# A change to a kernel

A Trainium2 kernel in raw Bass. Each change is traced through the code before it is run; then its result is given, and at the end why.

## The inputs

From the reference program:

~~~python
D_MODEL = 1024
BATCH = 1
SEQ = 4096
DEPTH = 1
DEC_BATCH = 1
DEC_SEQ = 64
PAST_LEN = 512
CHUNK = 64
GROUP_W = D_MODEL // 4
D_MIX = 4 * GROUP_W
N_SPLITS = 11
IN_COLS = N_SPLITS * GROUP_W
CONV_A_W = 3
CONV_B_W = 31
POOL_WINDOWS = (2, 4, 8, 16)
POOL_GROUPS = len(POOL_WINDOWS)
POOL_CH = GROUP_W // POOL_GROUPS
POOL_HIST = max(POOL_WINDOWS) - 1
N_MEM = 256
MEM_HEADS = 4
MEM_HEAD_DIM = GROUP_W // MEM_HEADS
EPS = 1e-6
kernel_name = 'hymba_conv_pool_memory_streaming_encoder'
_drawn_inputs = setup_inputs
def setup_inputs(seed: int = 0) -> dict:
    key = jax.random.key(seed)
    ks = jax.random.split(key, 24)
    f = jnp.float32
    nrm = lambda k, shape, scale: jax.random.normal(k, shape, f) * scale
    return {
        'x_prompt': nrm(ks[0], (BATCH, SEQ, D_MODEL), 1.0),
        'x_sample': nrm(ks[1], (DEC_BATCH, DEC_SEQ, D_MODEL), 1.0),
        'mem_prompt': nrm(ks[2], (BATCH, N_MEM, D_MODEL), 1.0),
        'state_conv_a': nrm(ks[3], (DEPTH, DEC_BATCH, CONV_A_W - 1, GROUP_W), 1.0),
        'state_conv_b': nrm(ks[4], (DEPTH, DEC_BATCH, CONV_B_W - 1, GROUP_W), 1.0),
        'state_pool': nrm(ks[5], (DEPTH, DEC_BATCH, POOL_HIST, GROUP_W), 1.0),
        'cache_mem_k': nrm(ks[6], (DEPTH, DEC_BATCH, N_MEM, MEM_HEADS, MEM_HEAD_DIM), 1.0),
        'cache_mem_v': nrm(ks[7], (DEPTH, DEC_BATCH, N_MEM, MEM_HEADS, MEM_HEAD_DIM), 1.0),
        'norm_g': 1.0 + nrm(ks[8], (DEPTH, D_MODEL), 0.05),
        'w_in': nrm(ks[9], (DEPTH, D_MODEL, IN_COLS), D_MODEL ** -0.5),
        'conv_a_w': nrm(ks[10], (DEPTH, CONV_A_W, GROUP_W), CONV_A_W ** -0.5),
        'conv_b_w': nrm(ks[11], (DEPTH, CONV_B_W, GROUP_W), CONV_B_W ** -0.5),
        'conv_b_bias': nrm(ks[12], (DEPTH, GROUP_W), 0.02),
        'ln_b_g': 1.0 + nrm(ks[13], (DEPTH, GROUP_W), 0.05),
        'ln_b_b': nrm(ks[14], (DEPTH, GROUP_W), 0.02),
        'pool_w': nrm(ks[15], (DEPTH, POOL_GROUPS, POOL_CH, POOL_CH), POOL_CH ** -0.5),
        'pool_bias': nrm(ks[16], (DEPTH, GROUP_W), 0.02),
        'pool_scale': 1.0 + nrm(ks[17], (DEPTH, GROUP_W), 0.1),
        'mem_norm_g': 1.0 + nrm(ks[18], (DEPTH, D_MODEL), 0.05),
        'w_mem_k': nrm(ks[19], (DEPTH, D_MODEL, GROUP_W), D_MODEL ** -0.5),
        'w_mem_v': nrm(ks[20], (DEPTH, D_MODEL, GROUP_W), D_MODEL ** -0.5),
        'w_out': nrm(ks[21], (DEPTH, D_MIX, D_MODEL), D_MIX ** -0.5),
        'final_norm_g': 1.0 + nrm(ks[22], (D_MODEL,), 0.05),
    }
def setup_inputs(seed=0):
    import zlib
    import numpy as np
    out = dict(_drawn_inputs(seed))
    spreads = {}
    factors = {'state_pool': 2.917,
     'conv_b_bias': 8.0,
     'ln_b_g': 5.349,
     'ln_b_b': 21.346,
     'pool_bias': 8.0,
     'state_conv_a': 2.729,
     'cache_mem_k': 3.6,
     'cache_mem_v': 2.778,
     'pool_scale': 3.488}
    for name, (base, spread) in spreads.items():
        noise = np.random.default_rng([zlib.crc32(name.encode()), seed]).standard_normal(out[name].shape)
        drawn = base * np.exp(spread * noise) if base else spread * noise
        out[name] = __import__('jax').numpy.asarray(drawn.astype(out[name].dtype))
    for name, factor in factors.items():
        out[name] = (out[name] * factor).astype(out[name].dtype)
    return out
~~~

## The kernel

This version passes the check below. Parts that the changes do not touch are left out, as marked.

~~~python
from contextlib import ExitStack
import concourse.bass as bass
from concourse import mybir
F32 = mybir.dt.float32
F32R = mybir.dt.float32r
F16 = mybir.dt.float16
BF16 = mybir.dt.bfloat16
I32 = mybir.dt.int32
ACT = mybir.ActivationFunctionType
ALU = mybir.AluOpType
AX = mybir.AxisListType
P = 128
D = 1024
KT = D // P
GW = 256
CT = GW // P
# ... lines 17 to 20 left out
CHUNKS = SEQ // N
LAST = CHUNKS - 1
TA, TB, HP = 3, 31, 15
HA, HB = TA - 1, TB - 1
HEADS, HD, NMEM = 4, 64, 256
PAIRS, MT = HEADS // 2, NMEM // P
WINDOWS = (2, 4, 8, 16)
EPS = 1e-6
HALF = 512
# ... lines 30 to 32 left out
SLOTS = ["b_a", "b_v", "x_q", "c_u", "a_c", "a_x", "a_b", "a_g", "mix", "b_g", "zf", "c_g", "x_g",
         "zb", "t0", "t1", "t2", "t3"]
# ... lines 35 to 39 left out
    FIRST += [f"w{_n + AHEAD}"] if _n + AHEAD < NG else []
FIRST += ["zb", "n0", "n1", "n2", "n3"]
NFIRST = len(FIRST)
# ... lines 43 to 49 stand in the diff
MAGIC = 0x5F3759DF
NEWTON = 3
RSQRT = 4 + 2 * NEWTON
# ... lines 53 to 56 left out
def encoder_program(nc, x_prompt, x_sample, mem_prompt, state_conv_a, state_conv_b, state_pool,
# ... lines 58 to 62 left out
    with ctx:
        def sb(name, shape, dt=F32):
            return ctx.enter_context(nc.sbuf_tensor(name, shape, dt))
        def sem(name):
# ... lines 67 to 76 stand in the diff
        y_lo = sb("y_lo", [P, KT, N], F32R)
        xb = sb("xb", [P, D])
        ob = sb("ob", [P, 2, D])
        kt_hi = sb("kt_hi", [P, PAIRS, NMEM], F32R)
        kt_lo = sb("kt_lo", [P, PAIRS, NMEM], F32R)
        v_hi = sb("v_hi", [P, MT, PAIRS, 3 * HD], F32R)
        v_lo = sb("v_lo", [P, MT, PAIRS, 3 * HD], F32R)
        probs = sb("probs", [P, 2, 2, NMEM])
        kv = probs[:, :, :, :].rearrange("p b h m -> p b (h m)")
        pt_hi = sb("pt_hi", [P, 2, MT, N], F32R)
        pt_lo = sb("pt_lo", [P, 2, MT, N], F32R)
# ... lines 88 to 93 left out
        gate = sb("gate", [P, 3, CT, N])
        dq_hi = sb("dq_hi", [P, CT, N], F32R)
        dq_lo = sb("dq_lo", [P, CT, N], F32R)
# ... lines 97 to 113 stand in the diff
        tiny = sb("tiny", [P, CT])
        w_sq = sb("w_sq", [P, FT])
        w_exp = sb("w_exp", [P, FT])
# ... lines 117 to 129 left out
        U = [ctx.enter_context(nc.psum_tensor(f"u{b}", [P, HALF], F32)) for b in range(3)]
        sps = ctx.enter_context(nc.psum_tensor("sps", [P, 2, HALF], F32))
        qps = ctx.enter_context(nc.psum_tensor("qps", [P, 2, HALF], F32))
        ops = ctx.enter_context(nc.psum_tensor("ops", [P, HALF], F32))
# ... lines 134 to 137 left out
            def at(self, i, k):
                return i * self.per + k
        def signal(name, per=1):
            return Signal(name, per)
        def needed(value):
            return type(value) is not int or value > 0
        c_in, ident_ok, consts_ok, ctr, cev, pw_in, pw_ok = (
            signal(n) for n in ("c_in", "ident_ok", "consts_ok", "ctr", "cev", "pw_in", "pw_ok"))
        ramp_s, zero_ok, gf_in = signal("ramp_s"), signal("zero_ok"), signal("gf_in")
        mt_ready = signal("mt_ready")
        first_in = [signal(f"first_in{j}") for j in range(4)]
        w_in_ok = [signal(f"w_in_ok{g}") for g in range(NG)]
        gx_in, gm_in, gsq_ok, gx_ok, tiny_ok = (signal(n) for n in ("gx_in", "gm_in", "gsq_ok", "gx_ok", "tiny_ok"))
        wsq_ok, wscl_ok, whi_ok, wlo_ok = (signal(n) for n in ("wsq_ok", "wscl_ok", "whi_ok", "wlo_ok"))
        kw_in = [signal(f"kw_in{b}") for b in range(4)]
        mn_hi, mn_lo, kw_hi, kw_lo, kvp, kv_ok, kv_in, ktp, kt_h, kt_l, v_h, v_l = (
            signal(n) for n in ("mn_hi", "mn_lo", "kw_hi", "kw_lo", "kvp", "kv_ok", "kv_in", "ktp",
                                "kt_h", "kt_l", "v_h", "v_l"))
        st_in, stp, st_ok, stored_st = (signal(n) for n in ("st_in", "stp", "st_ok", "stored_st"))
        x_in = signal("x_in", 32)
        x_sq, x_v, x_scaled = signal("x_sq", 2), signal("x_v", 2 * RSQRT), signal("x_scaled", 2)
        h_hi_ok, h_lo_ok = signal("h_hi_ok", 4), signal("h_lo_ok", 4)
        u_ready = signal("u_ready", len(SLOTS))
        s_ready, pt_ready, pv_ready, o_piece = signal("s_ready", 2), signal("pt_ready", 2), signal("pv_ready", 2), signal("o_piece", PIECES)
        hist_ok, sig_ok, glu_ok, conv_step = signal("hist_ok", 3), signal("sig_ok"), signal("glu_ok"), signal("conv_step", 2 * TB)
        bn_s, ln_v, zt_ok, zs_ok, bg_ok, yb_ok = (
            signal("bn_s", 2), signal("ln_v", RSQRT + 2 * NEWTON), signal("zt_ok"),
            signal("zs_ok"), signal("bg_ok"), signal("yb_ok"))
        ac_ok, va_ok, conv_a, ag_ok, ya_ok = signal("ac_ok"), signal("va_ok"), signal("conv_a", 4 * CT), signal("ag_ok"), signal("ya_ok")
        cu_ok, win_ok, d_ok, d_hi, d_lo, mix_ok, cg_ok, yc_ok = (
            signal("cu_ok"), signal("win_ok", 4), signal("d_ok"), signal("d_hi"), signal("d_lo"),
            signal("mix_ok"), signal("cg_ok"), signal("yc_ok"))
        q_hi, q_lo, nmax_ok, exp_ok, rcp_ok, p_ok = (
# ... lines 171 to 178 stand in the diff
            if type(i) is int and i == 0:
                n = FIRST.index(name)
                return n + 1, U[n % 3]
            k = SLOTS.index(name)
            if type(i) is int and i == CHUNKS:
                return NFIRST + len(SLOTS) * (CHUNKS - 1) - 2 + k + 1, U[(NFIRST - 2 + k) % 3]
            return (i - 1) * len(SLOTS) + NFIRST + k + 1, U[(NFIRST + k) % 3]
        EMPTIED = {"b_a": (sig_ok, 1), "b_v": (glu_ok, 1), "x_q": (q_lo, 1), "c_u": (cu_ok, 1),
                   "a_c": (ac_ok, 1), "a_x": (va_ok, 1), "a_b": (conv_a, 4 * CT), "a_g": (ag_ok, 1),
                   "mix": (mix_ok, 1), "b_g": (bg_ok, 1), "zf": (zt_ok, 1), "c_g": (cg_ok, 1),
                   "x_g": (xg_ok, 1), "zb": (zs_ok, 1)}
        EMPTIED |= {f"w{g}": (wscl_ok, 3 * g + 1) for g in range(NG)}
        def emptied(i, name):
            if type(i) is int and i == 0:
# ... lines 193 to 198 left out
            else:
                k = SLOTS.index(name)
                order = SLOTS[:-2] if type(i) is int and i == CHUNKS else SLOTS
# ... lines 202 to 213 left out
        w_out_v = w_out[0].rearrange("(k p) (h c) -> h k p c", p=P, c=HALF)
        def pos(name):
            return ORDER.index(name) * CT
# ... lines 217 to 223 stand in the diff
            return w_raw(j).rearrange("p k c -> p (k c)")
        block = ctx.enter_context(nc.Block())
        @block.sync
        def _(sp):
# ... lines 228 to 230 left out
            def load_memory_weights(k):
                if k >= 4:
                    sp.wait_ge(kw_lo.sem, k - 3)
                sp.dma_start(raw[:, k % 4, 0:GW], w_mem_k[0, k * P:(k + 1) * P, :]).then_inc(kw_in[k % 4].sem, 16)
                sp.dma_start(raw[:, k % 4, GW:2 * GW], w_mem_v[0, k * P:(k + 1) * P, :]).then_inc(kw_in[k % 4].sem, 16)
# ... lines 236 to 245 left out
            sp.dma_start(gm[:, :], mem_norm_g[0].partition_broadcast(P)).then_inc(gm_in.sem, 16)
            load_split(2)
            load_split(3)
            sp.wait_ge(u_ready.sem, FIRST.index("t1") + 1)
# ... lines 250 to 262 left out
            for k in range(4, KT):
                load_memory_weights(k)
            sp.wait_ge(kw_lo.sem, KT)
            load_split(NG - 1)
            sp.wait_ge(kv_ok.sem, 2)
            for dst, off in ((new_k, 0), (new_v, GW)):
                sp.dma_start(dst[0, 0].rearrange("(t p) h d -> p t (h d)", p=P), kv[:, :, off:off + GW]).then_inc(kv_in.sem, 16)
            def store_states(k, outs):
                sp.wait_ge(st_ok.sem, 2 * k + 2)
                (a, b, c) = outs
# ... lines 273 to 296 stand in the diff
                            sp.dma_start(kv_s[:, :, off:off + GW], src[0, 0].rearrange("(t p) h d -> p t (h d)", p=P)).then_inc(kv_in.sem, 16)
                        sp.dma_start(z[0:HB, 0, :], state_conv_b[0, 0]).then_inc(st_in.sem, 16)
                        sp.dma_start(z[0:HP, 1, :], state_pool[0, 0]).then_inc(st_in.sem, 16)
                        sp.dma_start(yc[0:HA, 1, :], state_conv_a[0, 0]).then_inc(st_in.sem, 16)
                    if q == 8 and x_next is not None:
# ... lines 302 to 307 stand in the diff
                if type(i) is int and i >= LAST:
                    store_states(i - LAST, ((new_a_p, new_b_p, new_c_p), (new_a_s, new_b_s, new_c_s))[i - LAST])
# ... lines 310 to 312 left out
            def prompt_chunk(i, here, nxt, after):
                sync_chunk(i, N, [x_prompt[0, bass.ds(h, P), :] for h in here], [y_prompt[0, bass.ds(h, P), :] for h in here],
# ... lines 315 to 320 stand in the diff
            prompt_chunk(LAST - 1, [(LAST - 1) * N, (LAST - 1) * N + P], LAST * N + P, None)
            prompt_chunk(LAST, [LAST * N, LAST * N + P], None, None)
# ... lines 323 to 328 left out
        def _(pe):
            def three(out, a_hi, a_lo, b_hi, b_lo, first, last):
                nc.tensor.matmul(out, a_hi, b_hi, start=first, stop=False)
                nc.tensor.matmul(out, a_hi, b_lo, start=False, stop=False)
                return nc.tensor.matmul(out, a_lo, b_hi, start=False, stop=last)
            def transposes(i, names, j, rows=xb):
                m = j[1]
                pe.wait_ge(x_scaled.sem, j[0] + 1)
                for h, name in enumerate(names):
# ... lines 338 to 340 left out
                    _, bank = slot(i, name)
# ... lines 342 to 344 left out
                    ins.then_inc(u_ready.sem, 1)
            def weight_sums(g):
# ... lines 347 to 349 left out
                _, bank = slot(0, f"w{g}")
                nc.tensor.matmul(bank[:, 0:CT], ones[:, :], tiny[:, :], start=True, stop=False)
                pe.wait_ge(wsq_ok.sem, CT * (g + 1))
                nc.tensor.matmul(bank[:, 0:CT], ones[:, :], w_sq[:, CT * g:CT * g + CT], start=False,
                                 stop=True).then_inc(u_ready.sem, 1)
            def project(i, n, name):
# ... lines 356 to 358 left out
                _, bank = slot(i, name)
                if name == ORDER[0]:
                    pe.wait_ge(h_lo_ok.sem, h_lo_ok.at(i, 4 if n == N else 2))
                for c in range(CT):
                    if type(i) is int and i == 0:
# ... lines 364 to 368 left out
                ins.then_inc(u_ready.sem, 1)
            def scores(i, n, p):
                nt = len(tiles(n))
                if p == 0:
                    pe.wait_ge(q_lo.sem, q_lo.at(i, 1))
                    if not (type(i) is int and i == 0):
                        pe.wait_ge(r_ok.sem, r_ok.at(i, -2))
# ... lines 376 to 385 left out
            def probs_t(i, n, p):
                nt = len(tiles(n))
                if p == 0:
                    if not (type(i) is int and i == 0):
                        pe.wait_ge(r_ok.sem, r_ok.at(i, 0))
# ... lines 391 to 399 left out
                ins.then_inc(pt_ready.sem, 1)
# ... lines 401 to 412 left out
            def mix(i, n):
# ... lines 414 to 416 left out
                _, bank = slot(i, "mix")
                pe.wait_ge(d_lo.sem, d_lo.at(i, 1))
                if type(i) is int and i == 0:
# ... lines 420 to 423 left out
                ins.then_inc(u_ready.sem, 1)
            def z_rows(i, n):
# ... lines 426 to 428 left out
                _, bank = slot(i, "zf")
                pe.wait_ge(conv_step.sem, conv_step.at(i, 2 * TB))
                for t, t0, m in tiles(n):
                    for c in range(CT):
                        ins = nc.tensor.transpose(bank[0:m, t * GW + c * P:t * GW + (c + 1) * P],
                                                  z[:, c, t0:t0 + m], ident[:, :])
                ins.then_inc(u_ready.sem, 1)
            def z_back(i, n):
                free = emptied(i, "zb")
                if free:
                    pe.wait_ge(*free)
                _, bank = slot(i, "zb")
                pe.wait_ge(zt_ok.sem, zt_ok.at(i, 1))
                for t, t0, m in tiles(n):
                    for c in range(CT):
                        ins = nc.tensor.transpose(bank[:, c * N + t0:c * N + t0 + m],
                                                  zt[0:m, t, c * P:(c + 1) * P], ident[0:m, 0:m])
                ins.then_inc(u_ready.sem, 1)
            def out_half(i, n, half, nxt=None):
                banks = sps if half == 0 else qps
                if half == 0:
                    pe.wait_ge(exp_ok.sem, exp_ok.at(i, 4 if n == N else 2))
                else:
                    pe.wait_ge(pt_lo_ok.sem, pt_lo_ok.at(i, 4))
                for a in range(KT):
# ... lines 454 to 461 stand in the diff
                    ins.then_inc(o_piece.sem, 1)
                    if half == 1 and a == 5 and type(i) is int and i == LAST:
                        keys_t(1)
                    if nxt and a == 5:
                        transposes(i, *nxt)
            def keys_t(k):
                if k == 0:
                    pe.wait_ge(kv_ok.sem, 2)
                else:
                    pe.wait_ge(kv_in.sem, 64)
                    pe.wait_ge(yx_ok.sem, yx_ok.at(LAST, 1))
                for p in range(PAIRS):
                    for t in range(MT):
                        ins = nc.tensor.transpose(ops[:, p * NMEM + t * P:p * NMEM + (t + 1) * P],
                                                  (kv, kv_s)[k][:, t, p * P:(p + 1) * P], ident[:, :])
# ... lines 477 to 484 left out
            def memory_products():
                pe.wait_ge(mn_lo.sem, 4)
                for k in range(KT):
                    pe.wait_ge(kw_lo.sem, k + 1)
                    for t in range(MT):
                        ins = three(sps[:, t, :], y_hi[:, k, t * P:(t + 1) * P], y_lo[:, k, t * P:(t + 1) * P],
                                    wo_hi[:, k % WST, :], wo_lo[:, k % WST, :], k == 0, k == KT - 1)
                    ins.then_inc(kvp.sem, 1)
            def chunk(i, n, nxt):
                first = type(i) is int and i == 0
                def prj(name):
                    project(i, n, name)
                    g = ORDER.index(name) + AHEAD
                    if first and g < NG:
                        weight_sums(g)
                project(i, n, "b_a")
                if first:
# ... lines 502 to 530 left out
                if nxt:
                    transposes(i, *nxt[0])
                out_half(i, n, 0)
                out_half(i, n, 1, nxt[1] if len(nxt) > 1 else None)
            def states_out(n):
                for src, ln, b, off in ((glu, HB, 0, 0), (cu, HP, 0, GW), (va, HA, 1, 0)):
# ... lines 537 to 550 left out
            def next_tiles(i, names=("t0", "t1", "t2", "t3")):
                return [(names[0:2], (2 * i + 4, P)), (names[2:4], (2 * i + 5, P))]
            chunk(0, N, next_tiles(0, ("n0", "n1", "n2", "n3")))
# ... lines 554 to 559 stand in the diff
            for c in range(CT):
                nc.tensor.transpose(ops[:, c * P:c * P + HB], z[0:HB, 0, c * P:(c + 1) * P], ident[0:HB, 0:HB])
# ... lines 562 to 567 left out
            pe.wait_ge(r_ok.sem, r_ok.at(CHUNKS, 2))
            states_out(SAMPLE)
        @block.scalar
        def _(act):
            def at(i, name):
                n, bank = slot(i, name)
                act.wait_ge(u_ready.sem, n)
                return bank[:, :].rearrange("p (c n) -> p c n", c=CT)
# ... lines 576 to 581 left out
            def squares(j, m, i=0, rows=xb, loaded=None):
                act.wait_ge(loaded or x_in.sem, 16 if loaded else 16 * (j - 3))
                if needed(j):
                    act.wait_ge(x_v.sem, RSQRT * j)
                if needed(o_sq.at(i, 0)):
                    act.wait_ge(o_sq.sem, o_sq.at(i, 0))
                nc.scalar.activation(junk[0:m, :], rows[0:m, :], ACT.Square,
                                     accum_out=X_SQ[0:m, 0:1]).then_inc(x_sq.sem, 1)
            def rows_hi(i, names, j, t, m):
                for h, name in enumerate(names):
                    n, bank = slot(i, name)
# ... lines 593 to 603 stand in the diff
                    if j > 1:
                        act.wait_ge(wsq_ok.sem, j - 1)
                    nc.scalar.activation(junkw[:, j % 2, :], w_flat(j), ACT.Square, accum_out=w_sq[:, j:j + 1]).then_inc(wsq_ok.sem, 1)
            def w_high(g):
# ... lines 608 to 610 left out
                for j in (CT * g, CT * g + 1):
                    nc.scalar.activation(w_hi[:, j], w_raw(j), ACT.Copy, scale=w_scl[:, j:j + 1]).then_inc(whi_ok.sem, 1)
            def exps(i, n, p):
                nt = len(tiles(n))
                for t, t0, m in tiles(n):
# ... lines 616 to 618 left out
                    if s >= 2:
                        act.wait_ge(pt_ready.sem, pt_ready.at(i, (s - 2) // nt + 1))
                    elif type(i) is int and i == 0:
                        act.wait_ge(kv_in.sem, 32)
                        act.wait_ge(v_l.sem, 1)
                    else:
                        act.wait_ge(pt_ready.sem, pt_ready.at(i, 0))
                        if type(i) is int and i == CHUNKS:
# ... lines 627 to 632 left out
            def probs_hi(i, n, p):
                act.wait_ge(pt_ready.sem, pt_ready.at(i, p + 1))
                if needed(pv_ready.at(i, p)):
                    act.wait_ge(pv_ready.sem, pv_ready.at(i, p))
                for h in range(2):
                    src = qps[:, h, :].rearrange("p (k n) -> p k n", k=MT)[:, :, 0:n]
                    nc.scalar.activation(pt_hi[:, h, :, 0:n], src, ACT.Copy).then_inc(pt_hi_ok.sem, 1)
            def y_high(i, n, k, src, s):
                act.wait_ge(s.sem, s.at(i, 1))
                nc.scalar.activation(y_hi[:, k:k + CT, 0:n], src, ACT.Copy).then_inc(y_hi_ok.sem, 1)
            def keys_values_hi(k):
                act.wait_ge(ktp.sem, k + 1)
                if k == 1:
                    act.wait_ge(pv_ready.sem, pv_ready.at(LAST, 2))
                if k == 0:
                    act.wait_ge(zero_ok.sem, 3)
                nc.scalar.activation(kt_hi[:, :, :], ops[:, :].rearrange("p (a m) -> p a m", a=PAIRS), ACT.Copy,
                                     scale=HD ** -0.5).then_inc(kt_h.sem, 1)
                for t in range(MT):
                    src = (kv, kv_s)[k][:, t, GW:2 * GW].rearrange("p (a h d) -> p a h d", a=PAIRS, h=2)
                    dst = v_hi[:, t].rearrange("p a (s d) -> p a s d", s=3)[:, :, 0::2, :]
                    ins = nc.scalar.activation(dst, src, ACT.Copy)
                ins.then_inc(v_h.sem, 1)
            def states_ok(k):
                act.wait_ge(stp.sem, 2 * k + 1)
                nc.scalar.activation(ya[0:HB, 0, :], sps[0:HB, 0, 0:GW], ACT.Copy)
                nc.scalar.activation(ya[0:HP, 1, :], sps[0:HP, 0, GW:2 * GW], ACT.Copy).then_inc(st_ok.sem, 1)
                nc.scalar.activation(yc[0:HA, 0, :], sps[0:HA, 1, 0:GW], ACT.Copy).then_inc(st_ok.sem, 1)
            def memory_hi(t):
                for h in range(2):
                    src = mem_t[2 * t + h].rearrange("p (k c) -> p k c", k=4)
                    act.wait_ge(mt_ready.sem, 2 * t + h + 1)
                    nc.scalar.activation(y_hi[:, 4 * h:4 * h + 4, t * P:(t + 1) * P], src, ACT.Copy).then_inc(mn_hi.sem, 1)
            def kw(k):
                b = k % 4
                act.wait_ge(kw_in[b].sem, 32 * (k // 4 + 1))
                if needed(k - WST + 1):
                    act.wait_ge(kvp.sem, k - WST + 1)
                nc.scalar.activation(wo_hi[:, k % WST, :], raw[:, b, :], ACT.Copy).then_inc(kw_hi.sem, 1)
            def chunk(i, n, nxt):
                first = type(i) is int and i == 0
# ... lines 674 to 690 left out
                if nxt:
                    squares(nxt[0][1], nxt[0][3], i)
                scaled_out(i, n, "x_q", dq_hi[:, :, 0:n], ACT.Copy, q_hi)
                prepare(2)
                if first:
                    for k in range(4, KT):
                        kw(k)
                    act.wait_ge(pw_in.sem, 64)
                    nc.scalar.activation(pw_hi[:, :, :], ya[:, 0, :].rearrange("p (c m) -> p c m", c=CT), ACT.Copy).then_inc(pw_ok.sem, 1)
                    act.wait_ge(kvp.sem, KT)
                    nc.scalar.activation(kv[:, :, :], sps[:, :, :], ACT.Copy).then_inc(kv_ok.sem, 2)
                act.wait_ge(hist_ok.sem, hist_ok.at(i, 3))
                if needed(d_ok.at(i, 0)):
                    act.wait_ge(d_ok.sem, d_ok.at(i, 0))
                scaled_out(i, n, "c_u", cu[:, :, HP:HP + n], ACT.Copy, cu_ok)
                prepare(3)
                if first:
                    keys_values_hi(0)
                exps(i, n, 0)
                scaled_out(i, n, "a_c", gate[:, 1, :, 0:n], ACT.Copy, ac_ok)
# ... lines 711 to 714 left out
                act.wait_ge(d_ok.sem, d_ok.at(i, 1))
                act.wait_ge(s_ready.sem, s_ready.at(i, 2))
                nc.scalar.activation(dq_hi[:, :, 0:n], yc[:, :, 0:n], ACT.Copy).then_inc(d_hi.sem, 1)
# ... lines 718 to 728 left out
                act.wait_ge(glu_ok.sem, glu_ok.at(i, 1))
                scaled_out(i, n, "b_g", gate[:, 0, :, 0:n], ACT.Silu, bg_ok)
# ... lines 731 to 738 stand in the diff
                u = at(i, "zb")
                for c in range(CT):
                    ins = nc.scalar.activation(z[:, c, 0:n], u[:, c, 0:n], ACT.Silu,
                                               scale=cst[:, c, R_LNG:R_LNG + 1], bias=cst[:, c, R_LNB:R_LNB + 1])
                ins.then_inc(zs_ok.sem, 1)
# ... lines 744 to 757 stand in the diff
                    act.wait_ge(o_v.sem, o_v.at(i, 0))
                for t, _, m in tiles(n):
                    if needed(o_sq.at(i, t)):
                        act.wait_ge(o_sq.sem, o_sq.at(i, t))
                    if nxt:
                        act.wait_ge(x_sq.sem, nxt[-1][1] + 1)
                    nc.scalar.activation(junk[0:m, :], ob[0:m, t, :], ACT.Square,
                                         accum_out=O_SQ[0:m, t:t + 1]).then_inc(o_sq.sem, 1)
                if type(i) is int and i >= LAST:
                    states_ok(i - LAST)
            squares(0, P, rows=ob[:, 0], loaded=first_in[0].sem)
            act.wait_ge(gx_in.sem, 16)
            nc.scalar.activation(junkw[:, 0, :], gx[:, :], ACT.Square, accum_out=G_SQ).then_inc(gsq_ok.sem, 1)
            squares(1, P, rows=ob[:, 1], loaded=first_in[1].sem)
            act.wait_ge(gsq_ok.sem, 1)
            w_squares(0)
            rows_hi(0, ("t0", "t1"), 0, 0, P)
            w_squares(1)
            rows_hi(0, ("t2", "t3"), 1, 1, P)
            w_high(0)
            act.wait_ge(ctr.sem, 1)
            nc.scalar.activation(cst[:, :, :], ops[:, 0:CT * NR].rearrange("p (c r) -> p c r", c=CT), ACT.Copy).then_inc(cev.sem, 1)
            squares(2, P, loaded=first_in[2].sem)
            w_squares(2)
            squares(3, P, rows=ob[:, 0], loaded=first_in[3].sem)
# ... lines 783 to 787 left out
            with act.Fori(1, LAST) as i:
                chunk(i, N, next_tiles(i))
            chunk(LAST, N, [(("t0", "t1"), 2 * LAST + 4, 0, SAMPLE)])
            chunk(CHUNKS, SAMPLE, [])
        @block.vector
        def _(dve):
            def at(i, name):
                n, bank = slot(i, name)
                dve.wait_ge(u_ready.sem, n)
                return bank[:, :].rearrange("p (c n) -> p c n", c=CT)
            def rsqrt(s, i, k, sq, v, w, y, mul, add=EPS):
                if needed(s.at(i, k)):
# ... lines 800 to 815 left out
            def rows_rms(j, m):
                dve.wait_ge(x_sq.sem, j + 1)
                if needed(j):
                    dve.wait_ge(x_scaled.sem, j)
                rsqrt(x_v, 0, RSQRT * j, X_SQ[0:m, 0:1], X_V[0:m, 0:1], X_SH[0:m, 0:1], X_Y[0:m, 0:1], 1.0 / D)
            def rows_scale(j, m, gain=gx, rows=xb):
                dve.wait_ge(x_v.sem, RSQRT * (j + 1))
                nc.vector.scalar_tensor_tensor(rows[0:m, :], rows[0:m, :], X_Y[0:m, 0:1], gain[0:m, :],
                                               ALU.mult, ALU.mult).then_inc(x_scaled.sem, 1)
            def rows_lo(i, names, hi_base, t, m):
                for h, name in enumerate(names):
                    n, bank = slot(i, name)
                    dve.wait_ge(h_hi_ok.sem, hi_base + h + 1)
# ... lines 829 to 838 stand in the diff
                                        ALU.bitwise_and).then_inc(gx_ok.sem, 1)
                dve.wait_ge(gx_ok.sem, 1)
# ... lines 841 to 845 left out
            def w_scale(g):
                n, bank = slot(0, f"w{g}")
                o = slice(CT * g, CT * g + CT)
                dve.wait_ge(u_ready.sem, n)
# ... lines 850 to 856 left out
            def w_low(g):
                dve.wait_ge(wscl_ok.sem, 3 * g + 3)
                for j in (CT * g, CT * g + 1):
# ... lines 860 to 862 left out
                    nc.vector.scalar_tensor_tensor(w_lo[:, j].rearrange("p k c -> p (k c)"), w_flat(j), w_scl[:, j:j + 1],
                                                   w_hi[:, j].rearrange("p k c -> p (k c)"),
                                                   ALU.mult, ALU.subtract).then_inc(wlo_ok.sem, 1)
# ... lines 866 to 897 left out
            def probs_lo(i, n, p):
                for h in range(2):
                    dve.wait_ge(pt_hi_ok.sem, pt_hi_ok.at(i, 2 * p + h + 1))
                    src = qps[:, h, :].rearrange("p (k n) -> p k n", k=MT)[:, :, 0:n]
                    nc.vector.tensor_tensor(pt_lo[:, h, :, 0:n], src, pt_hi[:, h, :, 0:n].bitcast(F32), ALU.subtract).then_inc(pt_lo_ok.sem, 1)
            def memory_lo(t):
                for h in range(2):
# ... lines 905 to 907 left out
                    nc.vector.tensor_tensor(y_lo[o], src, y_hi[o].bitcast(F32), ALU.subtract).then_inc(mn_lo.sem, 1)
            def kw(k):
                b = k % 4
                dve.wait_ge(kw_hi.sem, k + 1)
                nc.vector.tensor_tensor(wo_lo[:, k % WST, :], raw[:, b, :],
                                        wo_hi[:, k % WST, :].bitcast(F32), ALU.subtract).then_inc(kw_lo.sem, 1)
            def chunk(i, n, nxt):
                first = type(i) is int and i == 0
# ... lines 916 to 957 left out
                if first:
# ... lines 959 to 962 left out
                    nc.vector.tensor_tensor(pw_lo[:, :, :], ya[:, 0, :].rearrange("p (c m) -> p c m", c=CT),
                                            pw_hi[:, :, :].bitcast(F32), ALU.subtract).then_inc(pw_ok.sem, 1)
# ... lines 965 to 987 left out
                ins.then_inc(d_ok.sem, 1)
# ... lines 989 to 1003 left out
                nc.vector.tensor_tensor(dq_lo[:, :, 0:n], yc[:, :, 0:n], dq_hi[:, :, 0:n].bitcast(F32), ALU.subtract).then_inc(d_lo.sem, 1)
# ... lines 1005 to 1032 left out
                if needed(zt_ok.at(i, 0)):
                    dve.wait_ge(zt_ok.sem, zt_ok.at(i, 0))
                n_zf, bank = slot(i, "zf")
                dve.wait_ge(u_ready.sem, n_zf)
                for t, _, m in tiles(n):
                    ins = nc.vector.bn_stats(bn6[0:m, t, :], bank[0:m, t * GW:(t + 1) * GW])
# ... lines 1039 to 1048 left out
                rsqrt(ln_v, i, 0, mv[0:m0, 0:nt, 1], L_V[0:m0, 0:nt], L_SH[0:m0, 0:nt], L_Y[0:m0, 0:nt], 1.0)
                dve.wait_ge(ln_v.sem, ln_v.at(i, 4 + 2 * NEWTON * nt))
                for t, _, m in tiles(n):
# ... lines 1052 to 1059 stand in the diff
                                        gate[:, 2, :, 0:n], ALU.mult).then_inc(yx_ok.sem, 1)
                dve.wait_ge(zs_ok.sem, zs_ok.at(i, 1))
                dve.wait_ge(bg_ok.sem, bg_ok.at(i, 1))
# ... lines 1063 to 1080 stand in the diff
                dve.wait_ge(o_sq.sem, o_sq.at(i, nt))
                if needed(o_ok.at(i, 0)):
                    dve.wait_ge(o_ok.sem, o_ok.at(i, 0))
                rsqrt(o_v, i, 0, O_SQ[0:m0, 0:nt], O_V[0:m0, 0:nt], O_SH[0:m0, 0:nt], O_Y[0:m0, 0:nt], 1.0 / D)
# ... lines 1085 to 1090 left out
            def add_half(i, n, half):
                banks = sps if half == 0 else qps
                dve.wait_ge(o_piece.sem, o_piece.at(i, (half + 1) * KT))
                for t, _, m in tiles(n):
                    if half == 0:
                        dve.wait_ge(res_in[t].sem, res_in[t].at(i, 16))
                    c = slice(half * HALF, (half + 1) * HALF)
                    nc.vector.tensor_tensor(ob[0:m, t, c], banks[0:m, t, :], ob[0:m, t, c], ALU.add).then_inc(r_ok.sem, 1)
            def keys_values_lo(k):
                dve.wait_ge(kt_h.sem, k + 1)
                nc.vector.scalar_tensor_tensor(kt_lo[:, :, :], ops[:, :].rearrange("p (a m) -> p a m", a=PAIRS),
                                               HD ** -0.5, kt_hi[:, :, :].bitcast(F32), ALU.mult, ALU.subtract).then_inc(kt_l.sem, 1)
                dve.wait_ge(v_h.sem, k + 1)
                for t in range(MT):
                    src = (kv, kv_s)[k][:, t, GW:2 * GW].rearrange("p (a h d) -> p a h d", a=PAIRS, h=2)
                    hi = v_hi[:, t].rearrange("p a (s d) -> p a s d", s=3)[:, :, 0::2, :]
                    lo = v_lo[:, t].rearrange("p a (s d) -> p a s d", s=3)[:, :, 0::2, :]
                    ins = nc.vector.tensor_tensor(lo, src, hi.bitcast(F32), ALU.subtract)
                ins.then_inc(v_l.sem, 1)
# ... lines 1110 to 1124 left out
            rows_rms(0, P)
            gain_scale()
            rows_scale(0, P, gx, ob[:, 0])
            rows_rms(1, P)
            rows_scale(1, P, gx, ob[:, 1])
            rows_lo(0, ("t0", "t1"), 0, 0, P)
            w_scale(0)
            rows_lo(0, ("t2", "t3"), 2, 1, P)
# ... lines 1133 to 1136 left out
            rows_rms(2, P)
            dve.wait_ge(gm_in.sem, 16)
            rows_scale(2, P, gm)
            w_low(1)
            rows_rms(3, P)
            rows_scale(3, P, gm, ob[:, 0])
# ... lines 1143 to 1146 left out
            with dve.Fori(1, LAST) as i:
                chunk(i, N, next_tiles(i))
            chunk(LAST, N, [(2 * LAST + 4, 4 * LAST + 4, SAMPLE, 0, ("t0", "t1"))])
# ... lines 1150 to 1160 left out
        def _(pool):
            def y_low(i, n, k, src, a):
                pool.wait_ge(y_hi_ok.sem, y_hi_ok.at(i, a + 1))
                nc.gpsimd.tensor_tensor(y_lo[:, k:k + CT, 0:n], src, y_hi[:, k:k + CT, 0:n].bitcast(F32),
                                        ALU.subtract).then_inc(y_lo_ok.sem, 1)
# ... lines 1166 to 1173 stand in the diff
                pool.wait_ge(win_ok.sem, win_ok.at(i, 2))
                nc.gpsimd.tensor_tensor(sa[:, 1, 6:S2 + n], sb_[:, 1, 4:S4 + n], sb_[:, 1, 0:S4 + n - 4], ALU.add).then_inc(win_ok.sem, 1)
                pool.wait_ge(win_ok.sem, win_ok.at(i, 3))
                r = slice(HD, P)
                last = nc.gpsimd.tensor_tensor(sb_[r, 1, S4:S4 + n], sa[r, 1, S2:S2 + n], sa[r, 1, S2 - 8:S2 + n - 8], ALU.add)
                if first:
                    last.then_inc(ramp_s.sem, 1)
                    pool.wait_ge(ramp_s.sem, 5)
                    nc.gpsimd.tensor_tensor(sa[0:HD, :, S2:S2 + 16], sa[0:HD, :, S2:S2 + 16], ramp[0:HD], ALU.mult)
# ... lines 1183 to 1203 left out
            with pool.Fori(1, LAST) as i:
                chunk(i, N)
            chunk(LAST, N)
# ... lines 1207 to 1210 left out
_OUTS = [(1, SEQ, D), (1, SAMPLE, D), (1, 1, HA, GW), (1, 1, HB, GW), (1, 1, HP, GW),
         (1, 1, NMEM, HEADS, HD), (1, 1, NMEM, HEADS, HD), (1, 1, HA, GW), (1, 1, HB, GW), (1, 1, HP, GW)]
# ... lines 1213 to 1227 left out
~~~

## The check

Each version is built for the chip and then run in the instruction-level simulator with its race detector on. The run must end, and the outputs must be finite and agree with the reference within bounds. A version can fail by a data race, a semaphore race, a deadlock, NaN or inf, wrong values, a read of memory that it has not written, or a refusal by the build. The simulator fills memory that was never written with NaN and refuses most reads of bytes that still belong to an earlier tile.

## Change 1, to the kernel above

~~~diff
--- before.py
+++ after.py
@@ -43,7 +43,7 @@
 Y_ORDER = [0, 4, 6, 2]
 K_ORDER = [k + c for k in Y_ORDER for c in range(CT)]
 PIECES = 2 * KT
-RAW, WST = 8, 4
+RAW, WST, RING = 4, 4, 8
 R_AW, R_BW = 0, TA
 R_BIAS, R_LNG, R_LNB, R_PB, R_PS = range(TA + TB, TA + TB + 5)
 NR = TA + TB + 5
@@ -67,10 +67,12 @@
             return ctx.enter_context(nc.semaphore(name))
         w_hl = sb("w_hl", [P, 2, FT, KT, P], F16)
         w_hi, w_lo = w_hl[:, 0], w_hl[:, 1]
-        stage = sb("stage", [P, 2, KT, P])
-        raw = stage[:, :, :, :].rearrange("p a b c -> p (a b c)").rearrange("p (s n) -> p s n", n=HALF)
-        wo_hi = sb("wo_hi", [P, WST, HALF], F32R)
-        wo_lo = sb("wo_lo", [P, WST, HALF], F32R)
+        with (nc.sbuf_tensor("under_ring", [P, 8 * HALF], F32), nc.sbuf_tensor("stage", [P, 4 * HALF], F32) as stage,
+              nc.sbuf_tensor("gm", [P, D], F32) as gm, nc.sbuf_tensor("junkw", [P, 2, D], BF16) as junkw):
+            raw = stage[:, :].rearrange("p (s n) -> p s n", n=HALF)
+        ring = sb("ring", [P, RING, 2, HALF], F32R)
+        wo_hi, wo_lo = ring[:, :, 0], ring[:, :, 1]
+        wo_split = nc.dram_tensor("wo_split", (PIECES, P, 2, HALF), F32).ap()
         h_hi = sb("h_hi", [P, KT, N], F16)
         h_lo = sb("h_lo", [P, KT, N], F16)
         y_hi = sb("y_hi", [P, KT, N], F32R)
@@ -97,17 +99,15 @@
         S2, S4 = HP - 1, HP - 3
         sa = sb("sa", [P, CT, S2 + N])
         sb_ = sb("sb4", [P, CT, S4 + N])
-        zt = sa[:, :, :].rearrange("p a b -> p (a b)")[:, 0:2 * GW].rearrange("p (t c) -> p t c", t=2)
+        zt = sb("zt", [P, 2, GW])
         junk = sb("junk", [P, D], BF16)
-        raws = [raw[:, b, :] for b in range(4)] + [kv[:, b, :] for b in range(MT)] + [
+        raws = [kv[:, b, :] for b in range(MT)] + [
             win[:, :, :].rearrange("p a b -> p (a b)")[:, 0:HALF] for win in (sb_, sa)]
         kv_s = gate[:, 0:MT, :, :].rearrange("p b c n -> p b (c n)")
         pw_hi = sb("pw_hi", [P, CT, P], F32R)
         pw_lo = sb("pw_lo", [P, CT, P], F32R)
         gf = sb("gf", [P, D])
         gx = sb("gx", [P, D])
-        gm = sb("gm", [P, D])
-        junkw = sb("junkw", [P, 2, D], BF16)
         iramp = sb("iramp", [P, CT, 16], I32)
         ident = sb("ident", [P, P])
         ones = sb("ones", [P, P])
@@ -171,8 +171,9 @@
             signal("q_hi"), signal("q_lo"), signal("nmax_ok", 2), signal("exp_ok", 4), signal("rcp_ok", 4), signal("p_ok", 4))
         pt_hi_ok, pt_lo_ok, xg_ok, yx_ok = signal("pt_hi_ok", 4), signal("pt_lo_ok", 4), signal("xg_ok"), signal("yx_ok")
         y_hi_ok, y_lo_ok = signal("y_hi_ok", 4), signal("y_lo_ok", 4)
-        raw_in = [signal(f"raw_in{b}", 16 * PIECES // RAW) for b in range(RAW)]
-        wo_hi_ok, wo_lo_ok = signal("wo_hi_ok", PIECES), signal("wo_lo_ok", PIECES)
+        raw_in = [signal(f"raw_in{b}") for b in range(RAW)]
+        wo_hi_ok, wo_lo_ok, wo_kept = signal("wo_hi_ok"), signal("wo_lo_ok"), signal("wo_kept")
+        wo_in = [signal(f"wo_in{b}", 16 * PIECES // RING) for b in range(RING)]
         res_in, stored = [signal(f"res_in{t}", 16) for t in range(2)], [signal(f"stored{t}", 16) for t in range(2)]
         r_ok, o_sq, o_v, o_ok = signal("r_ok", 4), signal("o_sq", 2), signal("o_v", RSQRT + 2 * NEWTON), signal("o_ok")
         def slot(i, name):
@@ -217,7 +218,7 @@
         def w_raw(j):
             g = j // CT + 1
             if g == NG:
-                return stage[:, j % 2]
+                return stage[:, (j % 2) * D:(j % 2 + 1) * D].rearrange("p (k c) -> p k c", c=P)
             return (w_hi, w_lo)[j % 2][:, CT * g:CT * g + CT].rearrange("p a k c -> p (a k c)").bitcast(F32).rearrange(
                 "p (k c) -> p k c", c=P)
         def w_flat(j):
@@ -273,24 +274,29 @@
                 sp.dma_start(b[0, 0], ya[0:HB, 0, :]).then_inc(stored_st.sem, 16)
                 sp.dma_start(c[0, 0], ya[0:HP, 1, :]).then_inc(stored_st.sem, 16)
                 sp.dma_start(a[0, 0], yc[0:HA, 0, :]).then_inc(stored_st.sem, 16)
+            def keep(q):
+                sp.wait_ge(wo_lo_ok.sem, q + 1)
+                sp.dma_start(wo_split[q], ring[:, q % RING].bitcast(F32)).then_inc(wo_kept.sem, 16)
             def sync_chunk(i, n, x_here, y_here, x_next, x_after):
-                if type(i) is int and i == 0:
+                first = type(i) is int and i == 0
+                if first:
                     sp.wait_ge(wlo_ok.sem, FT)
                 for t, _, m in tiles(n):
-                    if not (type(i) is int and i == 0):
+                    if not first:
                         sp.wait_ge(stored[t].sem, stored[t].at(i, 0))
                     sp.dma_start(ob[0:m, t, :], x_here[t]).then_inc(res_in[t].sem, 16)
+                if first:
+                    sp.wait_ge(pt_ready.sem, 2)
+                    sp.wait_ge(d_ok.sem, 1)
                 for q in range(PIECES):
-                    if q == 4:
-                        sp.wait_ge(pt_ready.sem, pt_ready.at(i, 2))
-                    elif q == 6:
-                        sp.wait_ge(d_ok.sem, d_ok.at(i, 1))
-                    elif q == 7:
-                        sp.wait_ge(u_ready.sem, slot(i, "zb")[0])
-                    elif q >= RAW or q < 4 and not (type(i) is int and i == 0):
-                        sp.wait_ge(wo_lo_ok.sem, wo_lo_ok.at(i, q - RAW + 1))
                     half, k = q // KT, K_ORDER[q % KT]
-                    sp.dma_start(raws[q % RAW], w_out_v[half, k]).then_inc(raw_in[q % RAW].sem, 16)
+                    if first:
+                        if q >= RAW:
+                            keep(q - RAW)
+                        sp.dma_start(raws[q % RAW], w_out_v[half, k]).then_inc(raw_in[q % RAW].sem, 16)
+                    else:
+                        sp.wait_ge(o_piece.sem, o_piece.at(i, q - RING + 1))
+                        sp.dma_start(ring[:, q % RING].bitcast(F32), wo_split[q]).then_inc(wo_in[q % RING].sem, 16)
                     if type(i) is int and i == LAST and q == KT:
                         sp.wait_ge(y_lo_ok.sem, y_lo_ok.at(LAST, 4))
                         for src, off in ((cache_mem_k, 0), (cache_mem_v, GW)):
@@ -302,6 +308,9 @@
                         v = NFIRST - 2 if type(i) is int and i == 0 else i * len(SLOTS) + NFIRST - 2
                         sp.wait_ge(u_ready.sem, v)
                         sp.dma_start(xb[:, :], x_next).then_inc(x_in.sem, 16)
+                if first:
+                    for q in range(PIECES - RAW, PIECES):
+                        keep(q)
                 if x_after is not None:
                     sp.wait_ge(u_ready.sem, i * len(SLOTS) + NFIRST)
                     sp.dma_start(xb[0:x_after.shape[0], :], x_after).then_inc(x_in.sem, 16)
@@ -315,6 +324,7 @@
                            x_prompt[0, bass.ds(nxt, P), :] if nxt is not None else None,
                            x_prompt[0, bass.ds(after, P), :] if after is not None else x_sample[0] if nxt is not None else None)
             prompt_chunk(0, [0, P], N + P, 2 * N)
+            sp.wait_ge(wo_kept.sem, 16 * PIECES)
             with sp.Fori(1, LAST - 1) as i:
                 h0, h1, nx, af = (sp.snap(i * N + t) for t in (0, P, N + P, 2 * N))
                 prompt_chunk(i, [h0, h1], nx, af)
@@ -454,8 +464,11 @@
                     q = half * KT + a
                     if half == 0 and a % CT == 0:
                         pe.wait_ge(y_lo_ok.sem, y_lo_ok.at(i, a // CT + 1))
-                    pe.wait_ge(wo_lo_ok.sem, wo_lo_ok.at(i, q + 1))
-                    k, s = K_ORDER[a], q % WST
+                    k, s = K_ORDER[a], q % RING
+                    if type(i) is int and i == 0:
+                        pe.wait_ge(wo_lo_ok.sem, q + 1)
+                    else:
+                        pe.wait_ge(wo_in[s].sem, wo_in[s].at(i - 1, 16 * (q // RING + 1)))
                     for t, t0, m in tiles(n):
                         ins = three(banks[0:m, t, :], y_hi[:, k, t0:t0 + m], y_lo[:, k, t0:t0 + m],
                                     wo_hi[:, s, :], wo_lo[:, s, :], a == 0, a == KT - 1)
@@ -554,6 +567,7 @@
             with pe.Fori(1, LAST) as i:
                 chunk(i, N, next_tiles(i))
             chunk(LAST, N, [(("t0", "t1"), (2 * LAST + 4, SAMPLE))])
+            pe.wait_ge(r_ok.sem, r_ok.at(LAST, 2))
             states_out(N)
             pe.wait_ge(kt_l.sem, 2)
             pe.wait_ge(st_in.sem, 48)
@@ -593,11 +607,12 @@
                     act.wait_ge(u_ready.sem, n)
                     src = bank[:, :].rearrange("p (k c) -> p k c", k=4)[:, :, 0:m]
                     nc.scalar.activation(h_hi[:, 4 * h:4 * h + 4, t * P:t * P + m], src, ACT.Copy).then_inc(h_hi_ok.sem, 1)
-            def piece_hi(i, q):
-                act.wait_ge(raw_in[q % RAW].sem, raw_in[q % RAW].at(i, 16 * (q // RAW + 1)))
-                if needed(o_piece.at(i, q - WST + 1)):
-                    act.wait_ge(o_piece.sem, o_piece.at(i, q - WST + 1))
-                nc.scalar.activation(wo_hi[:, q % WST, :], raws[q % RAW], ACT.Copy).then_inc(wo_hi_ok.sem, 1)
+            def piece_hi(q):
+                act.wait_ge(raw_in[q % RAW].sem, 16 * (q // RAW + 1))
+                if q >= RING:
+                    act.wait_ge(o_piece.sem, q - RING + 1)
+                    act.wait_ge(wo_kept.sem, 16 * (q - RING + 1))
+                nc.scalar.activation(wo_hi[:, q % RING, :], raws[q % RAW], ACT.Copy).then_inc(wo_hi_ok.sem, 1)
             def w_squares(g):
                 act.wait_ge(w_in_ok[g].sem, 16 * CT)
                 for j in (CT * g, CT * g + 1):
@@ -731,8 +746,9 @@
                 y_high(i, n, 0, ya[:, :, 0:n], ya_ok)
                 act.wait_ge(va_ok.sem, va_ok.at(i, 1))
                 scaled_out(i, n, "c_g", gate[:, 1, :, 0:n], ACT.Silu, cg_ok)
-                for q in range(WST):
-                    piece_hi(i, q)
+                if first:
+                    for q in range(RAW):
+                        piece_hi(q)
                 scaled_out(i, n, "x_g", gate[:, 2, :, 0:n], ACT.Silu, xg_ok)
                 y_high(i, n, 4, yc[:, :, 0:n], yc_ok)
                 y_high(i, n, 6, gate[:, 2, :, 0:n], yx_ok)
@@ -744,14 +760,18 @@
                 if nxt:
                     rows_hi(i, nxt[0][0], *nxt[0][1:])
                 y_high(i, n, 2, z[:, :, 0:n], yb_ok)
-                for q in range(WST, PIECES):
-                    piece_hi(i, q)
-                    if q == KT + 1 and len(nxt) > 1:
-                        squares(nxt[1][1], nxt[1][3], i)
-                    if type(i) is int and i == LAST and q == PIECES - 1:
-                        keys_values_hi(1)
-                    if q == KT + 7 and len(nxt) > 1:
-                        rows_hi(i, nxt[1][0], *nxt[1][1:])
+                if first:
+                    for q in range(RAW, KT + 2):
+                        piece_hi(q)
+                if len(nxt) > 1:
+                    squares(nxt[1][1], nxt[1][3], i)
+                if first:
+                    for q in range(KT + 2, PIECES):
+                        piece_hi(q)
+                if type(i) is int and i == LAST:
+                    keys_values_hi(1)
+                if len(nxt) > 1:
+                    rows_hi(i, nxt[1][0], *nxt[1][1:])
                 nt = len(tiles(n))
                 act.wait_ge(r_ok.sem, r_ok.at(i, 2 * nt))
                 if needed(o_v.at(i, 0)):
@@ -829,10 +849,10 @@
                     src = bank[:, :].rearrange("p (k c) -> p k c", k=4)[:, :, 0:m]
                     o = (slice(None), slice(4 * h, 4 * h + 4), slice(t * P, t * P + m))
                     nc.vector.tensor_tensor(h_lo[o], src, h_hi[o], ALU.subtract).then_inc(h_lo_ok.sem, 1)
-            def piece_lo(i, q):
-                dve.wait_ge(wo_hi_ok.sem, wo_hi_ok.at(i, q + 1))
-                nc.vector.tensor_tensor(wo_lo[:, q % WST, :], raws[q % RAW],
-                                        wo_hi[:, q % WST, :].bitcast(F32), ALU.subtract).then_inc(wo_lo_ok.sem, 1)
+            def piece_lo(q):
+                dve.wait_ge(wo_hi_ok.sem, q + 1)
+                nc.vector.tensor_tensor(wo_lo[:, q % RING, :], raws[q % RAW],
+                                        wo_hi[:, q % RING, :].bitcast(F32), ALU.subtract).then_inc(wo_lo_ok.sem, 1)
             def gain_scale():
                 dve.wait_ge(gsq_ok.sem, 1)
                 nc.vector.tensor_scalar(G_EXP.bitcast(I32), G_SQ.bitcast(I32), 1, EXP_MASK, ALU.logical_shift_right,
@@ -1052,8 +1072,9 @@
                     ins = nc.vector.tensor_scalar(zt[0:m, t, :], bank[0:m, t * GW:(t + 1) * GW], mv[0:m, t, 0:1],
                                                   L_Y[0:m, t:t + 1], ALU.subtract, ALU.mult)
                 ins.then_inc(zt_ok.sem, 1)
-                for q in range(WST):
-                    piece_lo(i, q)
+                if first:
+                    for q in range(RAW):
+                        piece_lo(q)
                 dve.wait_ge(xg_ok.sem, xg_ok.at(i, 1))
                 dve.wait_ge(pv_ready.sem, pv_ready.at(i, 2))
                 nc.vector.tensor_tensor(gate[:, 2, :, 0:n], ops[:, :].rearrange("p (c n) -> p c n", c=CT)[:, :, 0:n],
@@ -1063,18 +1084,23 @@
                 nc.vector.tensor_tensor(z[:, :, 0:n], z[:, :, 0:n], gate[:, 0, :, 0:n], ALU.mult).then_inc(yb_ok.sem, 1)
                 if nxt:
                     rows_lo(i, nxt[0][4], nxt[0][1], 0, nxt[0][2])
-                for q in range(WST, PIECES):
-                    piece_lo(i, q)
-                    if q == KT + 2 and len(nxt) > 1:
-                        rows_rms(nxt[1][0], nxt[1][2])
-                    if q == KT + 5 and len(nxt) > 1:
-                        rows_scale(nxt[1][0], nxt[1][2])
-                    if q == KT + 3:
-                        add_half(i, n, 0)
-                    if type(i) is int and i == LAST and q == PIECES - 1:
-                        keys_values_lo(1)
-                    if q == KT + 7 and len(nxt) > 1:
-                        rows_lo(i, nxt[1][4], nxt[1][1], 1, nxt[1][2])
+                if first:
+                    for q in range(RAW, KT + 3):
+                        piece_lo(q)
+                if len(nxt) > 1:
+                    rows_rms(nxt[1][0], nxt[1][2])
+                    rows_scale(nxt[1][0], nxt[1][2])
+                if first:
+                    for q in range(KT + 3, KT + 5):
+                        piece_lo(q)
+                add_half(i, n, 0)
+                if first:
+                    for q in range(KT + 5, PIECES):
+                        piece_lo(q)
+                if type(i) is int and i == LAST:
+                    keys_values_lo(1)
+                if len(nxt) > 1:
+                    rows_lo(i, nxt[1][4], nxt[1][1], 1, nxt[1][2])
                 add_half(i, n, 1)
             def normalise(i, n):
                 nt, m0 = len(tiles(n)), min(n, P)
@@ -1166,8 +1192,6 @@
             def chunk(i, n):
                 first = type(i) is int and i == 0
                 pool.wait_ge(cu_ok.sem, cu_ok.at(i, 1))
-                if needed(zs_ok.at(i, 0)):
-                    pool.wait_ge(zs_ok.sem, zs_ok.at(i, 0))
                 nc.gpsimd.tensor_tensor(sa[:, :, 0:S2 + n], cu[:, :, 1:HP + n], cu[:, :, 0:HP + n - 1], ALU.add).then_inc(win_ok.sem, 1)
                 pool.wait_ge(win_ok.sem, win_ok.at(i, 1))
                 nc.gpsimd.tensor_tensor(sb_[:, :, 0:S4 + n], sa[:, :, 2:S2 + n], sa[:, :, 0:S2 + n - 2], ALU.add).then_inc(win_ok.sem, 1)
~~~

### Trace

1. Hunks in order.
- Constants: `RAW` 8→4, new `RING` = 8.
- Allocation: `under_ring`, `stage`, `gm`, `junkw` are allocated and freed, then `ring` [P,8,2,512]; `wo_hi`/`wo_lo` become views of it; new DRAM `wo_split`.
- `zt` gets its own tensor; `raws` = kv0, kv1, `sb_`, `sa`; `gm`, `junkw` leave the later list.
- Signals: `raw_in`, `wo_hi_ok`, `wo_lo_ok` per 1; new `wo_kept`, `wo_in[0..7]` per 32.
- `w_raw`: new view of `stage`.
- Sync: `keep(q)`; chunk 0 loads raws, later chunks reload `ring`; wait `wo_kept` ≥ 256.
- PE: `out_half` waits; `r_ok` wait before `states_out`.
- ACT `piece_hi`, DVE `piece_lo`: chunk 0 only; neighbours unrolled.
- Pool: the `zs_ok` wait is removed.

2. Layout per partition. `under_ring` 8×512×4 = 16384 B, `stage` 8192, `gm` 4096, `junkw` 2×1024×2 = 4096: sum 32768. `ring` is 8×2×512×4 = 32768, 4096 B per slot. If placed in order, slots 0–3 cover `under_ring`, 4–5 `stage`, 6 `gm`, 7 `junkw`. The allocator's placement is not printed. Old: `stage` at least 8192, `wo_hi`+`wo_lo` 16384, `gm`+`junkw` 8192 = 32768. Growth is `zt`, 2048 B; the total cannot be formed.

3. Do the aliases collide? `kw(k)` writes slots `k % WST` = 0–3 only, away from `stage`. Slot 4 is first written by `piece_hi(4)`, after `raw_in[0]` ≥ 32, whose DMA follows `sp.wait_ge(wlo_ok.sem, FT)`: the last `w_low` read of `stage` is complete, and `kw_lo` ≥ KT was waited earlier on sync. The `junkw` writes in `w_squares` signal `wsq_ok`, which feeds `weight_sums`, `w_scale` and so `wlo_ok`; the gain square's write signals `gsq_ok`, which ACT waits for before them. `gm` is last read by `rows_scale(3, ..)`, whose `x_scaled` feeds the memory path to `kv_ok` ≥ 2, also waited on sync; the middle of that chain is partly left out. Each slot is written under the name `ring` before `keep` or PE reads it.

4. `w_raw`: halves 0:1024 and 1024:2048 of a 2048-column tensor, k = 8, c = 128. In bounds. `raw` has 4 slots, indexed `k % 4`.

5. Raw loads in chunk 0. q = 0..3 follow `pt_ready` ≥ 2 and `d_ok` ≥ 1, the waits that guarded kv and `sb_` before; `sa` formerly waited on "zb" because `zt` lived in it, and `zt` has moved. q = 4: `keep(0)` waits `wo_lo_ok` ≥ 1, so `piece_lo(0)`, and through `wo_hi_ok` `piece_hi(0)`, have finished with `raws[0]`. q = 15: `keep(11)` waits 12, freeing `raws[3]`. One DMA per `raw_in[b]` is in flight; `piece_hi(15)` waits 16×4 = 64, the fourth load. Closed.

6. Pool's lost wait. It protected `zt` inside `sa`. Pool of chunk 1 rewrites `sa` and `sb_`, read by `piece_lo(14)`, `piece_lo(15)` of chunk 0. Pool waits `cu_ok.at(1,1)`, an ACT copy behind PE's `c_u` projection of chunk 1, which PE issues after `pe.wait_ge(wo_lo_ok.sem, 16)`. Ordered.

7. Deadlock in chunk 0? Sync at q = 8 issues `keep(4)`, raw 8, then waits for the n1 transposes before `xb`. PE issues those before `out_half(0)`; they need `x_scaled`, not pieces above 8. ACT: `piece_hi(8)` needs `o_piece` ≥ 1, which needs `y_lo_ok` 1 and `wo_lo_ok` 1; all four `y_high` precede `piece_hi(4)`. `piece_hi(9)` needs raw 9, issued after `xb` and `keep(5)`. `squares` follows, then `piece_hi(10..15)`. DVE: `piece_lo(10)` precedes `rows_rms`, and ACT reaches `piece_hi(10)` after `squares`, which needs only earlier values. PE at q = 13 needs `wo_lo_ok` 14; DVE's `add_half(0)` before `piece_lo(13)` needs `o_piece` 8, already met. `piece_hi(15)` needs `o_piece` 8 and 128 on `wo_kept`; `keep(7)` goes out at q = 11. No cycle.

8. Reload in chunk i ≥ 1. Sync waits `o_piece` ≥ 16i + q − 7: i = 1, q = 0 gives 9, which is chunk 0's piece 8, the last PE reader of slot 0. q = 8 gives 17, piece 0 of chunk 1. The `keep` reads of the slots and the writes of `wo_split` are covered by `wo_kept` ≥ 256, the full total. PE waits `wo_in[s]` ≥ 32(i−1) + 16(q//8+1): i = 1 gives 16 for q = 0 and 32 for q = 8; i = 2, q = 0 gives 48. The next DMA on `wo_in[s]` waits for PE to use the previous one, so one is in flight per semaphore. At q = 8 sync needs PE's piece 0, which follows the first transposes; no cycle. The sample call of `sync_chunk` is left out.

9. Dtypes of the DMAs. Both sides are F32 through `.bitcast(F32)`. The Trainium skill, "DMA: Bandwidth & Descriptors", makes casting GpSimd-only and says a float32r destination always casts; the bitcast avoids that on sync. Shapes [128,2,512] match. Whether the builder accepts DMA-written data as a float32r matmul operand, the Trainium skill does not say.

10. `wo_kept` partial waits. `piece_hi(q)` waits 16(q−7): q = 8 → 16, q = 9 → 32, q = 15 → 128. All sixteen `keep` DMAs increment one semaphore. Is only one in flight? `keep(0)` is issued at q = 4 after `wo_lo_ok` ≥ 1, `keep(1)` at q = 5 after `wo_lo_ok` ≥ 2, `keep(2)`, `keep(3)` next. DVE runs `piece_lo(0..3)` back to back, and sync has no `wo_kept` wait between the issues. So four 512 KiB stores can be in flight together. The same skill page says completion is not FIFO per issuing engine, and that with two DMAs on one semaphore a wait for a multiple of 16 can pass on the later DMA's engine increments. Taken by itself, the value 16 can therefore be made of parts of `keep(0)`…`keep(3)`. `piece_hi(8)` then overwrites slot 0's hi half, and this wait alone is no proof that `keep(0)` has read it. Of the other lines, `o_piece` ≥ 1 covers PE only, and `raw_in[0]` ≥ 48 counts a different DMA; whether it orders this too is not checked here. The wait is ambiguous on every schedule, since the missing order is structural.

11. PE's new `r_ok.at(LAST, 2)` wait: `states_out` fills `sps`, read by `add_half(LAST, 0)`, which gives the first two increments. It replaces the order that the `wo_lo_ok` waits used to carry. DVE reaches `add_half(0)` before `keys_values_lo(1)`; no cycle.

12. Other orders lost in later chunks. `rows_scale` still waits `x_v`; `squares` keeps `x_in`, `x_v`, `o_sq`. `exps` writes `probs`, no longer a raw target after chunk 0; in chunk 1 it sits behind PE's scores, after `wo_lo_ok` 16. `zt` rewrite waits `zt_ok`; its order against `z_back` runs through left-out lines.

13. Weighing. Layout, counts and cycles close. The open fault is step 10, met in chunk 0 at `act.wait_ge(wo_kept.sem, 16)`. On that reading it is a wait that different DMA increments can meet; the resulting read/write race on `ring` slot 0 comes after it. A build refusal over the freed tensors or space is possible but not shown. Forecast: a semaphore race on `wo_kept`.

Verdict before the run: it fails with a semaphore race (chance of passing: 10 in 100).

### Result

The version passed the check. It also gave the right result on a Trainium2 chip.

## Why change 1 passed

A near version failed with a data race:

~~~text
PsumBankConflict: PSUM bank conflict (core 0): PE WRITE(sps) and the earlier DVE READ(sps) both use PSUM bank 3, partitions 0-31, and nothing orders them: the earlier instruction is DVE instruction #2915 and engine PE is only synchronized with DVE instructions through #2912.
Prior Instruction I-5884 : DVE TensorTensor wait:S[res_in0]>=256 out=[dt.float32@ob_set:[[2048, 128], [1, 512]]] in=[dt.float32@sps_set:[[1024, 128], [1, 512]], dt.float32@ob_set:[[2048, 128], [1, 512]]] op=AluOpType.add  update:S[r_ok]++1
[cut]
~~~

From that version to this one:

~~~diff
--- before.py
+++ after.py
@@ -68,5 +68,6 @@
         w_hl = sb("w_hl", [P, 2, FT, KT, P], F16)
         w_hi, w_lo = w_hl[:, 0], w_hl[:, 1]
-        with nc.sbuf_tensor("under_ring", [P, 8 * HALF], F32), nc.sbuf_tensor("stage", [P, 4 * HALF], F32) as stage,                 nc.sbuf_tensor("gm", [P, D], F32) as gm,                 nc.sbuf_tensor("junkw", [P, 2, D], BF16) as junkw:
+        with (nc.sbuf_tensor("under_ring", [P, 8 * HALF], F32), nc.sbuf_tensor("stage", [P, 4 * HALF], F32) as stage,
+              nc.sbuf_tensor("gm", [P, D], F32) as gm, nc.sbuf_tensor("junkw", [P, 2, D], BF16) as junkw):
             raw = stage[:, :].rearrange("p (s n) -> p s n", n=HALF)
         ring = sb("ring", [P, RING, 2, HALF], F32R)
@@ -567,4 +568,5 @@
                 chunk(i, N, next_tiles(i))
             chunk(LAST, N, [(("t0", "t1"), (2 * LAST + 4, SAMPLE))])
+            pe.wait_ge(r_ok.sem, r_ok.at(LAST, 2))
             states_out(N)
             pe.wait_ge(kt_l.sem, 2)
~~~

The easiest break was PSUM `sps` after chunk `LAST`. `states_out(N)` on PE likely writes `sps`, since `states_ok` copies from it, and DVE's `add_half(LAST, N, 0)` reads it. In the old kernel PE waited for `wo_lo_ok.at(i, q + 1)` on every piece, and `piece_lo(15)` completed behind `add_half(i, n, 0)`, issued at `q == KT + 3`. The change keeps `piece_lo` for chunk 0 only, so that order vanished. `pe.wait_ge(r_ok.sem, r_ok.at(LAST, 2))` restores it: with two tiles, the half-0 adds give increments 1 and 2.

The near version lacks this line. Its message shows PE WRITE(sps) unordered against DVE I-5884, an add of `sps` and `ob` updating `r_ok`. Its wait `res_in0>=256` is `res_in[0].at(i, 16)` with 16i + 16 = 256, so i = 15, tile 0: chunk `LAST` if N = 256 (N is not printed). The PE instruction is cut; likely a `states_out` write. The rule is the message's, and the Trainium skill, "PSUM — Partial Sum Buffer", agrees: two engines on one bank and quadrant need a semaphore.

The `wo_kept` waits 16 to 128 drew no report. The Trainium skill, "DMA: Bandwidth & Descriptors", warns that such counts can be filled by later DMAs. The simulator pass does not settle that for the chip, and the correct chip result shows only that no harm appeared there.

The trace in hindsight. Step 10 went wrong: "The wait is ambiguous on every schedule, since the missing order is structural", and step 13 forecast from it. Its numbers hold (16, 32, 128; 512 KiB per `keep`), and `keep(0..3)` do go out with no `wo_kept` wait between them. Assumed without checking: that `raw_in[0]` ≥ 48, the count of a different DMA, orders nothing here. Harm needs `keep(0)` still reading slot 0 when `piece_hi(8)` runs. The code shows the distance: `piece_hi(8)` also waits `raw_in[0]` ≥ 48, a load issued at q = 8 after `keep(4)`, and `o_piece` ≥ 1. That is proof, not margin: by the same skill page each engine's increment lands only after that engine's earlier writes, and `keep(0)` to `keep(4)` were issued before that load on the same queue and over the same 16 engines. Why the detector accepts the wait is not printed.

Step 11 found the real risk and the closing line. Step 8's one DMA in flight per `wo_in[s]` recounts correctly (9, 17; 16, 32, 48).

To carry over. When per-piece waits are confined to the first chunk, list what each removed wait ordered indirectly, above all a PSUM bank's last DVE read against PE's next write. A partial wait on a semaphore shared by in-flight DMAs is a hazard by the skill page, unless an earlier wait of the same engine already shows the counted DMAs complete, as `raw_in[0]` ≥ 48 does here; look for such a wait before forecasting a race.
